# A change to a kernel

A Trainium2 kernel in raw Bass. Each change is traced through the code before it is run; then its result is given, and at the end why.

## The inputs

From the reference program:

~~~python
D_MODEL = 1024
BATCH = 1
SEQ = 2048
DEPTH = 2
CHUNK = 64
D_MIX = D_MODEL
HEAD_DIM = 64
ATT_WIDTH = D_MIX // 2
ATT_HEADS = ATT_WIDTH // HEAD_DIM
ATT_KV_HEADS = ATT_HEADS // 4
ATT_GROUP = ATT_HEADS // ATT_KV_HEADS
KV_WIDTH = ATT_KV_HEADS * HEAD_DIM
WINDOW = 128
WINDOW_CHUNKS = WINDOW // CHUNK
POOL_WIDTH = D_MIX // 4
POOL_WINDOWS = (2, 4, 8, 16)
POOL_GROUPS = len(POOL_WINDOWS)
POOL_GROUP_DIM = POOL_WIDTH // POOL_GROUPS
RET_WIDTH = D_MIX // 4
RET_HEADS = RET_WIDTH // HEAD_DIM
ROPE_BASE = 10000.0
IN_SIZES = (ATT_WIDTH, KV_WIDTH, KV_WIDTH, POOL_WIDTH, RET_WIDTH, RET_WIDTH, RET_WIDTH, RET_WIDTH)
D_IN = sum(IN_SIZES)
IN_SPLITS = [int(s) for s in np.cumsum(IN_SIZES)[:-1]]
N_EXPERTS = 32
N_EXPERT_GROUPS = 8
EXPERTS_PER_GROUP = N_EXPERTS // N_EXPERT_GROUPS
TOP_K = 2
D_EXPERT = D_MODEL // 2
EPS = 1e-6
kernel_name = "hybrid_swa_pool_retention_grouped_moe"
_drawn_inputs = setup_inputs
def setup_inputs(seed: int = 0) -> dict:
    key = jax.random.key(seed)
    ks = jax.random.split(key, 16)
    f32 = jnp.float32
    n = lambda k, shape, sc: jax.random.normal(k, shape, f32) * sc
    return {
        "x": n(ks[0], (BATCH, SEQ, D_MODEL), 1.0),
        "norm_mix": 1.0 + n(ks[1], (DEPTH, D_MODEL), 0.1),
        "w_in": n(ks[2], (DEPTH, D_MODEL, D_IN), D_MODEL ** -0.5),
        "q_norm": 1.0 + n(ks[3], (DEPTH, HEAD_DIM), 0.1),
        "k_norm": 1.0 + n(ks[4], (DEPTH, HEAD_DIM), 0.1),
        "sinks": n(ks[5], (DEPTH, ATT_HEADS), 0.5),
        "pool_w": n(ks[6], (DEPTH, POOL_GROUPS, POOL_GROUP_DIM, POOL_GROUP_DIM), POOL_GROUP_DIM ** -0.5),
        "pool_scale": 1.0 + n(ks[7], (DEPTH, POOL_WIDTH), 0.1),
        "w_out": n(ks[8], (DEPTH, D_MIX, D_MODEL), 0.5 * D_MIX ** -0.5),
        "norm_ffn": 1.0 + n(ks[9], (DEPTH, D_MODEL), 0.1),
        "router_w": n(ks[10], (D_MODEL, N_EXPERTS), D_MODEL ** -0.5),
        "router_b": n(ks[11], (N_EXPERTS,), 0.01),
        "w_gate": n(ks[12], (DEPTH, N_EXPERTS, D_MODEL, D_EXPERT), D_MODEL ** -0.5),
        "w_up": n(ks[13], (DEPTH, N_EXPERTS, D_MODEL, D_EXPERT), D_MODEL ** -0.5),
        "w_down": n(ks[14], (DEPTH, N_EXPERTS, D_EXPERT, D_MODEL), 0.5 * D_EXPERT ** -0.5),
    }
def setup_inputs(seed=0):
    import zlib
    import numpy as np
    out = dict(_drawn_inputs(seed))
    spreads = {}
    factors = {'sinks': 6.636}
    for name, (base, spread) in spreads.items():
        noise = np.random.default_rng([zlib.crc32(name.encode()), seed]).standard_normal(out[name].shape)
        drawn = base * np.exp(spread * noise) if base else spread * noise
        out[name] = __import__('jax').numpy.asarray(drawn.astype(out[name].dtype))
    for name, factor in factors.items():
        out[name] = (out[name] * factor).astype(out[name].dtype)
    return out
~~~

## The kernel

This version passes the check below. Parts that the changes do not touch are left out, as marked.

~~~python
from contextlib import ExitStack
import numpy as np
import concourse.bass as bass
from concourse import mybir
P = 128
SEQ, D, DEPTH = 2048, 1024, 2
TILES = SEQ // P
DC = D // P
DIN = 2048
HD = 64
QW, KVW, UW, RW = 512, 128, 256, 256
Q0, K0, V0 = 0, QW, QW + KVW
# ... lines 13 to 15 left out
NE, DE = 32, 512
FC = DE // P
NT = 168
WIDTHS = (NT,) * 6 + (160,) * 2 + (155,) * 2 + (150,) * 3 + (140,) * 3 + (135,) * 8 + (P,) * 8
GROUPS = tuple(-(-w // 32) for w in WIDTHS)
TURN_GROUPS = sum(GROUPS)
GATHERS = (0,) + GROUPS[1:]
LANE_GATHERS = tuple(sum(GATHERS[b::2]) for b in range(2))
REST = WIDTHS[0] - P
GMAX = max(GROUPS)
PIECE = D // 4
ROUNDS = -(-SEQ // NT)
STRIDE = ROUNDS * NT
PADS = 512
EPS = 1e-6
BIG = 1e30
# ... lines 32 to 37 left out
ALU = mybir.AluOpType
ACT = mybir.ActivationFunctionType
X = mybir.AxisListType.X
CONSTS = {}
# ... lines 42 to 49 stand in the diff
def constant_arrays():
    c = np.zeros((P, NCONST), np.float64)
    def put(name, a):
        at, n = CONSTS[name]
        c[:, at:at + n] = np.asarray(a, np.float64).reshape(P, n)
    i, j = np.arange(P)[:, None], np.arange(P)[None, :]
    put("ident", i == j)
    put("before", i < j)
    put("ones", np.ones((P, P)))
    put("causal", i <= j)
    cur, first, prev = (np.zeros((P, 4, P)) for _ in range(3))
    for n, w in enumerate(WINDOWS):
        band = (j - i >= 0) & (j - i < w)
        cur[:, n] = band / w - (i == j)
        first[:, n] = band / np.minimum(j + 1, w) - (i == j)
        prev[:, n] = (j + P - i < w) / w
    put("pool_cur", cur)
    put("pool_first", first)
    put("pool_prev", prev)
    gamma = 1.0 - 2.0 ** (-5.0 - np.arange(4))
    g = np.zeros((2, 64, 2))
    for h in range(4):
        g[h % 2, :, h // 2] = gamma[h] ** P
# ... lines 73 to 79 stand in the diff
    put("place32", np.tile(np.arange(32), (P, 1)))
# ... lines 81 to 86 stand in the diff
    ang = (np.arange(SEQ, dtype=np.float32)[:, None] * freq[None, :]).astype(np.float64)
    at = (np.arange(SEQ) % P + 1)[:, None]
    scale = np.concatenate([gamma[None] ** at, gamma[None] ** -at * HD ** -0.5], 1)
    rot = np.stack([np.cos(ang), np.sin(ang)], 1)[:, :, None, :] * scale[:, None, :, None]
    pads = np.zeros((NE * STRIDE, 2), np.int32)
    pads[:, 0] = 4 * (SEQ + np.arange(NE * STRIDE) % (PADS // 2))
    return {"consts": c.astype(np.float32), "rot": rot.reshape(SEQ, 512).astype(np.float32),
            "pads": pads}
def by_quarters(a, axis):
    n = a.ndim - axis - 1
    a = a.reshape(a.shape[:axis] + (4, DC, 32) + a.shape[axis + 1:])
    return a.swapaxes(axis + 1, axis + 2).reshape(a.shape[:axis] + (D,) + a.shape[a.ndim - n:])
def by_chunks(a):
    return a.reshape(a.shape[:-1] + (4, DC, 32)).swapaxes(-3, -2).reshape(a.shape)
def small_parameters(norm_mix, norm_ffn, q_norm, k_norm, sinks, pool_w, pool_scale, router_w, router_b):
    both = lambda a: np.concatenate([a, a], 1)[:, :, None]
    per_chunk = lambda a: a.reshape(DEPTH, -1, P).transpose(0, 2, 1)
    heads = sinks.reshape(DEPTH, 2, 2, 2).transpose(0, 2, 3, 1)
    heads = np.broadcast_to(heads[:, :, None, :, :, None], (DEPTH, 2, 64, 2, 2, 2)).reshape(DEPTH, P, 8)
    maps = np.zeros((DEPTH, 2, 64, 2, 2, 64), pool_w.dtype)
    for g in range(4):
        maps[:, g % 2, :, g // 2, g % 2] = pool_w[:, g]
    maps = maps.reshape(DEPTH, P, 2 * P)
    router = np.broadcast_to(router_w.reshape(DC, P, NE).transpose(1, 0, 2).reshape(1, P, DC * NE), (DEPTH, P, DC * NE))
# ... lines 111 to 114 left out
def program(nc, x, small, w_in, w_out, w_gate, w_up, w_down, consts_d, rot_d, pads_d, out):
    hrows = nc.dram_tensor("hrows", (SEQ + PADS, D), F32).ap()
    table = nc.dram_tensor("table", (NE * STRIDE, 2), I32).ap()
    hpieces, opieces = (t.rearrange("t (a c) -> (t a) c", a=4) for t in (hrows, out))
    with ExitStack() as ctx:
        def sb(name, cols, dt=F32):
            return ctx.enter_context(nc.sbuf_tensor(name, [P, cols], dt))
        def sem(name):
            return ctx.enter_context(nc.semaphore(name))
        bank = [ctx.enter_context(nc.psum_tensor(f"bank{i}", [P, 512], F32)) for i in range(8)]
        bA, bB, bC, bD, bE, bF, bIP0, bIP1 = bank
        bIP = [bIP0, bIP1]
        cst = sb("cst", NCONST)
        def const(name, p0=0, p1=P):
            at, n = CONSTS[name]
            return cst[p0:p1, at:at + n]
        ident, before, ones, causal = (const(n) for n in ("ident", "before", "ones", "causal"))
# ... lines 132 to 139 left out
        gmix8, gffn = par[:, 0:8], par[:, 8:16]
# ... lines 141 to 143 left out
        rw = par[:, 284:540].rearrange("p (d e) -> p d e", d=DC)
# ... lines 145 to 149 left out
        tab = sb("tab", NE * GMAX * 2, I32)[:, :].rearrange("p (i g c) -> p i g c", i=NE, g=GMAX)
        quarter = sb("quarter", GMAX, I32)
        tab0 = sb("tab0", 4, I32)[:, :].rearrange("p (k c) -> p k c", k=2)
        row0 = sb("row0", 2, I32)
        order = sb("order", 32, I32)
        stat = sb("stat", 64)
        rf = [stat[:, 62 + k:63 + k] for k in range(2)]
        newton = sb("newton", 48)
        tok = sb("tok", 2)
        arena = sb("arena", ARENA)
        used = {"mix": 0, "moe": 0}
        def part(phase, n):
            at = used[phase]
            used[phase] = at + n
            assert used[phase] <= ARENA, used
            return arena[:, at:at + n]
        xf, xq = part("mix", D), part("mix", D)
        xr = [part("mix", D) for _ in range(2)]
        xT, hT = (part("mix", D).rearrange("p (d n) -> p d n", d=DC) for _ in range(2))
# ... lines 169 to 174 stand in the diff
        rt = [part("mix", 512).rearrange("p (n h d) -> p n h d", n=2, h=8) for _ in range(2)]
        qT = part("mix", 512).rearrange("p (g c j n) -> p g c j n", g=2, c=2, j=2)
        kTr = part("mix", 512).rearrange("p (g c r n) -> p g c r n", g=2, c=2, r=2)
        rT = part("mix", 512).rearrange("p (j n) -> p j n", j=4)
        pr = part("mix", 1024).rearrange("p (a g n) -> p a g n", a=2, g=4)
        prT = part("mix", 1024).rearrange("p (a g n) -> p a g n", a=2, g=4)
        v0w = [part("mix", 128) for _ in range(2)]
        upv = [part("mix", 256) for _ in range(2)]
        iT = part("mix", 512).rearrange("p (h n) -> p h n", h=4)
        dT = part("mix", 256).rearrange("p (j n) -> p j n", j=2)
        logits4 = dT[:, 0]
        state = [part("mix", 128).rearrange("p (j e) -> p j e", j=2) for _ in range(2)]
        kv = part("mix", 128).rearrange("p (j e) -> p j e", j=2)
        ysq, z = (part("mix", 256).rearrange("p (a j e) -> p a j e", a=2, j=2) for _ in range(2))
        yc = part("mix", 256)
# ... lines 190 to 196 stand in the diff
        slotf = part("mix", 2)
        sloti = [sb(f"sloti{b}", 2, I32) for b in range(2)]
        pay = [sb(f"pay{b}", 4, I32) for b in range(2)]
        xg, ysb = ([part("moe", GMAX * PIECE) for _ in range(2)] for _ in range(2))
        xT_all = [part("moe", DC * 32 * GMAX) for _ in range(2)]
        sgm_all, hTm_all = (part("moe", FC * NT) for _ in range(2))
        rows0 = [xg[0][:, 0:D], ysb[0][0:REST, 0:D]]
        piece = part("moe", NE * GMAX).bitcast(I32).rearrange("p (i g) -> p i g", i=NE)
        consts_full, pad_rows = sem("consts_full"), sem("pad_rows")
        par_full, wout_full = sem("par_full"), sem("wout_full")
        win_full = [sem(f"win_full{n}") for n in range(4)]
        xr_full, rt_full = ([sem(f"{n}_full{b}") for b in range(2)] for n in ("xr", "rt"))
# ... lines 209 to 215 stand in the diff
        pe_rows0, xT_part = sem("pe_rows0"), sem("xT_part")
        sumsq_f, rf_ready, hT_ready = sem("sumsq_f"), sem("rf_ready"), sem("hT_ready")
        proj_psum, proj_ready = sem("proj_psum"), sem("proj_ready")
        qk_ready, rope_ready, pe_qkrT = sem("qk_ready"), sem("rope_ready"), sem("pe_qkrT")
        qkT_ready, rT_ready, pe_scores = sem("qkT_ready"), sem("rT_ready"), sem("pe_scores")
        neg_max, exp_done, probs_ready = sem("neg_max"), sem("exp_done"), sem("probs_ready")
        inner_ready, pe_h2T, h2T_ready, pe_router = sem("inner_ready"), sem("pe_h2T"), sem("h2T_ready"), sem("pe_router")
        pe_ykv, kvd_read, ysq_ready, z_ready = sem("pe_ykv"), sem("kvd_read"), sem("ysq_ready"), sem("z_ready")
        exp_gate, silu_ready, yc_ready = sem("exp_gate"), sem("silu_ready"), sem("yc_ready")
        pe_pT, pT_ready, pe_lin, pool_ready = sem("pe_pT"), sem("pT_ready"), sem("pe_lin"), sem("pool_ready")
# ... lines 226 to 232 stand in the diff
        passed = sem("passed")
        slots_free = sem("slots_free")
        rounds_ready, keys_ready, pe_order = sem("rounds_ready"), sem("keys_ready"), sem("pe_order")
        gu_done, down_done = sem("gu_done"), sem("down_done")
        x_turned, xT_ready = sem("x_turned"), sem("xT_ready")
        y_turned, y_scaled = sem("y_turned"), sem("y_scaled")
        silu_done, hid_ready = sem("silu_done"), sem("hid_ready")
        x_adds = sem("x_adds")
# ... lines 241 to 247 left out
        def xT_at(b, w):
            return xT_all[b].rearrange("p (n w) -> p n w", n=DC)[:, :, 0:w]
        def windows(tile, at, n, stride, w):
            g = -(-w // 32)
            step = w // g
            first = tile[:, at:at + 32]
# ... lines 254 to 259 stand in the diff
            e.wait_ge(s, value)
            e.sem_inc(passed, 1)
        def steps(e, run):
            run(0, 0, True, False, False)
# ... lines 264 to 273 left out
        def experts(run):
            for i in range(NE):
                run(i, i // 2, i % 2, WIDTHS[i])
# ... lines 277 to 286 left out
        def _(e):
# ... lines 288 to 290 left out
            with e.Fori(0, DEPTH) as l:
                h0 = e.snap(halves)
                def load_x(dst, full, t):
                    with e.If(l == 0):
                        e.dma_start(dst, x[rows(t), :]).then_inc(full, 16)
                    with e.Else():
                        e.dma_start(dst, out[rows(t), :]).then_inc(full, 16)
                def load_par():
                    e.dma_start(par[:, :], small[bass.ds(l, 1)].rearrange("o p n -> p (o n)")).then_inc(par_full, 16)
# ... lines 300 to 334 left out
                def step(s, b, front, back, tail):
                    t0 = l * TILES + s
                    if tail:
                        wait_alone(e, h2n_ready, t0 - 1)
# ... lines 339 to 342 left out
                    if front:
# ... lines 344 to 351 left out
                        if tail:
                            wait_alone(e, x_stored, (t0 - 1) * 16)
                            wait_alone(e, pe_h2T, t0 - 1)
                        load_x(xr[b], xr_full[b], s)
                    if front and not back:
                        rest()
                    if back:
                        wait_alone(e, x_new, t0 * 2)
                        e.dma_start(out[rows(s - 1), :], xr[1 - b]).then_inc(x_stored, 16)
                def load_weights(i, b, n=None):
                    for g in range(2):
                        for k, w in enumerate((w_gate, w_up)):
                            src = w[bass.ds(l, 1), bass.ds(i, 1), :, :].rearrange("o u (p d) f -> p (o u d) f", d=DC)
                            e.dma_start(wexp[:, b, g, k * 2048:(k + 1) * 2048].rearrange("p (d f) -> p d f", d=4),
                                        src[:, 4 * g:4 * g + 4, :]).then_inc(w_full[g][b], 16)
                    if n is not None:
                        wait_alone(e, down_done, n + 1)
                    for k in range(2):
                        src = w_down[bass.ds(l, 1), bass.ds(i, 1), k * 256:(k + 1) * 256, :]
# ... lines 371 to 376 stand in the diff
                wait_alone(e, slots_written, (l + 1) * TILES * 32)
                load_table0(0)
                R = read_rounds(e, l)
                with e.Fori(0, R) as r:
                    h = e.snap(halves)
# ... lines 382 to 404 stand in the diff
            e.wait_ge(x_stored, DEPTH * TILES * 16)
            e.wait_ge(h_stored, DEPTH * TILES * 16)
            e.wait_ge(table_clear, DEPTH * 16)
            e.wait_ge(pad_rows, PADS // P * 32)
        @block.gpsimd
        def _(e):
# ... lines 411 to 417 left out
            e.memset(tab, 0)
            e.memset(tab0, 0)
            e.tensor_copy(quarter[:, :], const("quarter"))
            e.drain()
            e.tensor_copy(tab[:, :, :, 0], const("spare").unsqueeze(1).to_broadcast([P, NE, GMAX]))
# ... lines 423 to 427 left out
            with e.Fori(0, DEPTH) as l:
                def step(s, b, front, back, tail):
# ... lines 430 to 436 left out
                    if front:
# ... lines 438 to 454 left out
                        if back:
# ... lines 456 to 462 left out
                    if tail:
                        wait_alone(e, slots_ready, t0 - 1)
                        for k in range(2):
                            e.indirect_dma_start(
                                table, bass.IndirectOffsetOnAxis(ap=sloti[b][:, k:k + 1].bitcast(U32), axis=0),
# ... lines 468 to 472 left out
                wait_alone(e, h_stored, (l + 1) * TILES * 16)
                wait_alone(e, x_stored, (l + 1) * TILES * 16)
                e.wait_ge(pad_rows, PADS // P * 32)
# ... lines 476 to 481 stand in the diff
                        e.drain()
                        for k, n in enumerate((P, REST)):
                            e.indirect_dma_start(rows0[k], None, hrows, bass.IndirectOffsetOnAxis(
                                ap=row0[0:n, k:k + 1].bitcast(U32), axis=0)).then_inc(rows0_in[k], 16)
# ... lines 486 to 503 stand in the diff
                                ap=piece[:, i, g:g + 1].bitcast(U32), axis=0), ysb[b][:, g * PIECE:(g + 1) * PIECE], None,
                                compute_op=ALU.add).then_inc(added, 16)
                        wait_alone(e, added, (turn * TURN_GROUPS + groups_to(i + 1)) * 16)
                        e.nop().then_inc(x_adds, 1)
                    def expert(i, half, b, w):
                        gather(i, b, w)
                        if i >= 2:
                            add(i - 2, b, WIDTHS[i - 2])
                    experts(expert)
                    for i in (NE - 2, NE - 1):
                        add(i, i % 2, WIDTHS[i])
                    e.reg_add(halves, halves, NE // 2)
                    e.reg_add(turns, turns, 1)
        @block.scalar
        def _(e):
# ... lines 519 to 523 left out
            with e.Fori(0, DEPTH) as l:
                e.wait_ge(par_full, (l + 1) * 16)
                def sumsq_front(s, b):
                    e.wait_ge(xf_full, (l * TILES + s + 1) * 16)
                    a(squares, xf, ACT.Square, accum_out=stat[:, 0:1]).then_inc(sumsq_f, 1)
                sumsq_front(0, 0)
                def step(s, b, front, back, tail):
                    t0 = l * TILES + s
                    o = 1 - b
                    if back:
                        e.wait_ge(pe_qkrT, t0)
                        for g in range(2):
                            a(qT[:, g].rearrange("p c j n -> p j c n"),
                              bC[:, 256 * g:256 * g + 256].rearrange("p (j c n) -> p j c n", j=2, c=2), ACT.Copy, scale=qgs[:, 0:1])
                        a(kTr[:, :, :, o], bD[:, 0:256].rearrange("p (g c n) -> p g c n", g=2, c=2), ACT.Copy,
# ... lines 539 to 541 left out
                    if front:
# ... lines 543 to 547 left out
                        a(proj[b][:, 0:512], bIP0[:, :], ACT.Copy, scale=rf[b]).then_inc(proj_ready, 1)
                    if back:
                        e.wait_ge(neg_max, t0)
                        for k in range(2):
                            for g in range(4):
                                n = 4 * k + g
                                a(pr[:, k, g], (bC, bD)[k][:, g * P:(g + 1) * P], ACT.Exp, bias=stat[:, 16 + n:17 + n],
                                  scale=1.0, accum_out=stat[:, 24 + n:25 + n])
                        a(stat[:, 40:48], stat[:, 32:40], ACT.Exp).then_inc(exp_done, 1)
                    if front:
# ... lines 558 to 566 stand in the diff
                        e.wait_ge(pe_ykv, t0)
                        for k in range(2):
                            a(ysq[:, k], (bE, bF)[k][:, 256:384].rearrange("p (h e) -> p h e", h=2), ACT.Square)
                        e.drain().then_inc(ysq_ready, 1)
                    if front:
                        e.wait_ge(proj_psum, t0 * 4 + 3)
                        a(proj[b][:, 1024:1536], bIP0[:, :], ACT.Copy, scale=rf[b]).then_inc(proj_ready, 1)
                    if back:
                        e.wait_ge(pe_pT, t0)
                        for k in range(2):
                            a(prT[:, k].rearrange("p g n -> p (g n)"), (bC, bD)[k][:, :], ACT.Copy)
                        e.drain().then_inc(pT_ready, 1)
                        e.wait_ge(pe_lin, t0)
                        for j in range(2):
                            a(mixT[:, 4 + j], bB[:, j * P:(j + 1) * P], ACT.Copy, scale=pscale[:, j:j + 1])
                        e.drain().then_inc(pool_ready, 1)
                    if front:
                        e.wait_ge(proj_psum, t0 * 4 + 4)
                        a(proj[b][:, 1536:2048], bIP1[:, :], ACT.Copy, scale=rf[b]).then_inc(proj_ready, 1)
                    if back:
                        e.wait_ge(pe_pv, t0)
                        a(mixT[:, 0:4].rearrange("p j n -> p (j n)"), bF[:, :], ACT.Copy).then_inc(attn_ready, 1)
                        e.wait_ge(x_new, t0 * 2)
                        a(squares, xr[o], ACT.Square, accum_out=stat[:, 4:5]).then_inc(sumsq_2, 1)
                steps(e, step)
                R = read_rounds(e, l)
                with e.Fori(0, R):
                    h = e.snap(halves)
                    turn = e.snap(turns)
                    w0 = WIDTHS[0]
                    e.wait_ge(pe_rows0, turn + 1)
                    for d in range(4, DC):
# ... lines 599 to 604 stand in the diff
                            a(y, y, ACT.Copy, scale=tab[:, i, g, 1:2].bitcast(F32)).then_inc(y_scaled, 1)
                    def expert(i, half, b, w):
                        n = h * 2 + i
                        sgm = at_width(sgm_all, w)
# ... lines 609 to 616 left out
                    y_scale(NE - 1, 1)
                    e.reg_add(halves, halves, NE // 2)
                    e.reg_add(turns, turns, 1)
        @block.vector
        def _(e):
# ... lines 622 to 631 left out
            def rstd(dst, src, n):
                w = dst.shape[1]
                val, y, t = newton[:, 0:w], newton[:, 16:16 + w], newton[:, 32:32 + w]
                v.tensor_scalar(val, src, 1.0 / n, EPS, ALU.mult, ALU.add)
# ... lines 636 to 638 left out
                v.tensor_scalar(y.bitcast(I32), t.bitcast(I32), -1.0, float(0x5f3759df), ALU.mult, ALU.add)
                e.drain()
                for k in range(3):
# ... lines 642 to 645 left out
                    v.scalar_tensor_tensor(out=dst if k == 2 else y, in0=t, scalar=1.5, in1=y, op0=ALU.add, op1=ALU.mult)
                    e.drain()
            def bc(ap, shape):
                return ap.to_broadcast(shape)
            def norm_front(l, s, b):
                e.wait_ge(sumsq_f, l * TILES + s + 1)
                rstd(rf[b], stat[:, 0:1], D)
                e.nop().then_inc(rf_ready, 1)
# ... lines 654 to 659 stand in the diff
                e.drain()
                def xT_of(s):
                    e.wait_ge(xq_full, (l * TILES + s + 1) * 64)
                    v.transpose(xT.rearrange("p d (g n) -> p g d n", g=4), xq)
                    e.drain().then_inc(xq_turned, 1)
                def hT_of(s):
                    v.tensor_tensor(hT, xT, bc(gmix8.unsqueeze(2), [P, DC, P]), ALU.mult).then_inc(hT_ready, 1)
                e.wait_ge(x_adds, e.snap(halves) * 2 + 1)
                xT_of(0)
                hT_of(0)
                norm_front(l, 0, 0)
                def norm_2(s, o):
# ... lines 672 to 678 stand in the diff
                        e.wait_ge(h_stored, (t0 - 1) * 16)
                    v.tensor_scalar(h2n, xr[o], stat[:, 5:6], None, ALU.mult).then_inc(h2n_ready, 1)
                def step(s, b, front, back, tail):
                    t0 = l * TILES + s
                    o = 1 - b
                    if back:
                        e.wait_ge(pe_qkrT, t0)
                        v.tensor_copy(rT.rearrange("p j n -> p (j n)"), bE[:, :]).then_inc(rT_ready, 1)
                    if back:
                        e.wait_ge(pe_scores, t0)
                        for k in range(2):
                            v.tensor_tensor(iT.rearrange("p (j a) n -> p a j n", a=2)[:, k],
                                            (bE, bF)[k][:, 0:256].rearrange("p (j n) -> p j n", j=2),
                                            bc(causal.unsqueeze(1), [P, 2, P]), ALU.mult)
# ... lines 693 to 697 left out
                        for k in range(2):
                            v.tensor_reduce(stat[:, 8 + 4 * k:12 + 4 * k], (bC, bD)[k][:, :].rearrange("p (g n) -> p g n", g=4),
                                            X, ALU.max)
                        e.drain()
                        v.tensor_tensor(stat[:, 8:16], stat[:, 8:16], sink, ALU.max)
                        e.drain()
                        v.tensor_scalar(stat[:, 16:24], stat[:, 8:16], -1.0, None, ALU.mult)
                        v.tensor_tensor(stat[:, 32:40], sink, stat[:, 8:16], ALU.subtract)
# ... lines 706 to 714 stand in the diff
                    if back:
                        e.wait_ge(exp_gate, t0)
                        v.tensor_scalar(eg, eg, 1.0, None, ALU.add)
                        e.drain()
# ... lines 719 to 722 left out
                        v.tensor_tensor(stat[:, 24:32], stat[:, 24:32], stat[:, 40:48], ALU.add)
                        e.drain()
                        v.reciprocal(stat[:, 24:32], stat[:, 24:32])
                        e.drain()
                        v.tensor_tensor(pr.rearrange("p a g n -> p (a g) n"), pr.rearrange("p a g n -> p (a g) n"),
                                        bc(stat[:, 24:32].unsqueeze(2), [P, 8, P]), ALU.mult).then_inc(probs_ready, 1)
                    if front and has_next(s):
                        norm_front(l, s + 1, o)
                        xT_of(s + 1)
                    if back:
                        e.wait_ge(pe_ykv, t0)
                        v.tensor_tensor(kv, bB[:, 0:128].rearrange("p (j e) -> p j e", j=2), state[o], ALU.add)
                        v.tensor_copy(dT, bB[:, 256:512].rearrange("p (j n) -> p j n", j=2))
                        e.drain().then_inc(kvd_read, 1)
                        v.tensor_tensor(state[b], kv, bc(const("gamma").unsqueeze(2), [P, 2, HD]), ALU.mult)
# ... lines 738 to 767 left out
                    if back:
                        for k in range(2):
# ... lines 770 to 773 left out
                            v.tensor_tensor(xr[o][:, cols], xr[o][:, cols], bIP[k][:, :], ALU.add).then_inc(x_new, 1)
                            if k == 0 and front and has_next(s):
# ... lines 776 to 778 left out
                        if front:
# ... lines 780 to 782 left out
                def first_of(vals, width, top, hot, rev):
                    v.tensor_reduce(top, vals, X, ALU.max)
                    e.drain()
                    v.scalar_tensor_tensor(out=r32[:, 0:width], in0=vals, scalar=top, in1=rev, op0=ALU.is_equal, op1=ALU.mult)
                    e.drain()
                    v.tensor_reduce(top, r32[:, 0:width], X, ALU.max)
                    e.drain()
                    v.tensor_scalar(hot, rev, top, None, ALU.is_equal)
                    e.drain()
                def route(l, s, b):
                    e.wait_ge(exp_router, l * TILES + s - 1)
                    v.tensor_scalar(es, es, 1.0, None, ALU.add)
                    e.drain()
                    v.reciprocal(sc, es)
# ... lines 797 to 825 stand in the diff
                    e.drain()
                    v.tensor_tensor(stat[:, 3:4], stat[:, 6:7], stat[:, 7:8], ALU.add)
                    e.drain()
                    v.reciprocal(stat[:, 3:4], stat[:, 3:4])
                    e.drain()
                def place(l, s, b):
                    t0 = l * TILES + s
                    e.wait_ge(slots_free, t0 - 1)
                    v.tensor_scalar(pay[b][:, :].bitcast(F32).rearrange("p (k c) -> p k c", k=2)[:, :, 1], stat[:, 6:8],
# ... lines 835 to 841 stand in the diff
                    v.tensor_tensor(base[:, :], bE[:, 416:448], base[:, :], ALU.add)
                    v.tensor_tensor_reduce(junk, oh1, slots, 1.0, 0.0, ALU.mult, ALU.add, slotf[:, 0:1])
                    e.drain()
# ... lines 845 to 850 stand in the diff
                v.tensor_tensor(base[:, :], base[:, :], const("slot0"), ALU.subtract)
                e.drain()
                v.scalar_tensor_tensor(out=keys[:, :], in0=base[:, :], scalar=32.0, in1=const("keys"), op0=ALU.mult, op1=ALU.add)
                e.drain()
                v.tensor_tensor_reduce(junk, keys[:, :], ident[:, 0:32], 1.0, 0.0, ALU.mult, ALU.add, ranks[:, 0:1])
                e.drain()
                v.tensor_scalar(junk, keys[:, :], ranks[:, 0:1], None, ALU.is_gt)
                e.drain()
                v.tensor_reduce(ranks[:, 1:2], junk, X, ALU.add)
                e.drain()
                for k, what in enumerate((ranks[:, 0:1], const("token"))):
                    v.scalar_tensor_tensor(out=hot_keys[:, 32 * k:32 * k + 32], in0=const("place32"), scalar=ranks[:, 1:2],
                                           in1=bc(what, [P, 32]), op0=ALU.is_equal, op1=ALU.mult)
                e.drain().then_inc(keys_ready, 1)
                e.wait_ge(pe_order, l + 1)
                v.tensor_copy(order[:, :], bB[:, 32:64])
                v.tensor_scalar(junk, bB[:, 0:32], 1.0 / 32, None, ALU.mult)
                e.drain()
                v.tensor_tensor(junk, junk, const("per_width"), ALU.mult)
                e.drain()
                v.tensor_tensor(junk, junk, const("offset"), ALU.subtract)
                e.drain()
                v.tensor_reduce(count[:, 0:1], junk, X, ALU.max)
                e.drain()
                v.tensor_scalar(junk[:, 0:ROUNDS], const("thr"), count[:, 0:1], None, ALU.is_lt)
# ... lines 876 to 880 left out
                with e.Fori(0, R):
                    h = e.snap(halves)
                    turn = e.snap(turns)
                    def x_in(i, n, b, w):
                        xT = xT_at(b, w)
                        e.wait_ge(gathered[b], (turn * LANE_GATHERS[b] + lane_gathers_to(i)) * 16)
# ... lines 887 to 894 left out
                        v.tensor_tensor(xT, xT, bc(gffn8.unsqueeze(2), [P, DC, w]), ALU.mult).then_inc(xT_ready, 1)
# ... lines 896 to 906 left out
                    e.wait_ge(pe_rows0, turn + 1)
                    v.tensor_tensor(xT0[:, 0:4, 0:P], bA[:, :].rearrange("p (d n) -> p d n", d=4),
                                    bc(gffn8[:, 0:4].unsqueeze(2), [P, 4, P]), ALU.mult)
                    v.tensor_tensor(xT0[:, :, P:], bF[:, 0:DC * REST].rearrange("p (d n) -> p d n", d=DC),
                                    bc(gffn8.unsqueeze(2), [P, DC, REST]), ALU.mult).then_inc(xT_ready, 1)
# ... lines 912 to 931 left out
        def _(e):
# ... lines 933 to 940 left out
            with e.Fori(0, DEPTH) as l:
                e.wait_ge(y_turned, e.snap(halves) * 2 + 1)
                e.wait_ge(par_full, (l + 1) * 16)
                def step(s, b, front, back, tail):
# ... lines 945 to 964 left out
                    def rank(t0):
                        e.wait_ge(picks_ready, t0 - 1)
                        mm(bE[:, 384:416], before, pick, start=True, stop=True)
                        mm(bE[:, 416:448], ones, pick, start=True, stop=True).then_inc(pe_rank, 1)
# ... lines 969 to 987 left out
                    if back:
                        e.wait_ge(qkT_ready, t0)
                        for g in range(2):
                            for c in range(2):
                                for a in range(2):
# ... lines 993 to 996 left out
                                    if c == 0:
                                        f = kTr[ph, g].rearrange("p c r n -> p (c r) n")
                                        keys = f[:, o:4 - o:3 - 2 * o]
                                    else:
                                        keys = kTr[ph, g, :, o]
                                    mm(dst[:, at:at + P].rearrange("p (c n) -> p c n", c=2), q, keys, start=True, stop=True)
# ... lines 1003 to 1015 left out
                    if tail:
                        e.wait_ge(x_new, (t0 - 1) * 2)
                        for d in range(DC):
                            i = tr((bA, bB)[d // 4][:, (d % 4) * P:(d % 4) * P + P], xr[b][:, d * P:(d + 1) * P])
                        i.then_inc(pe_h2T, 1)
# ... lines 1021 to 1026 stand in the diff
                    chunk(2, (0, 4))
                    if tail:
                        e.wait_ge(parts_read, t0 - 1)
                        mm(bA[:, 256:288], logits4, const("fold"), start=True, stop=True).then_inc(pe_router, 1)
                    if back:
                        u = proj[o][:, U0:U0 + UW]
                        rv = proj[o][:, RV0:RV0 + RW]
                        for h in range(4):
                            ph = slice(64 * (h % 2), 64 * (h % 2) + 64)
                            mm(bB[ph, 64 * (h // 2):64 * (h // 2) + 64], rk[:, 256 + 64 * h:320 + 64 * h],
                               rv[:, 64 * h:64 * h + 64], start=True, stop=True)
                        for j in range(2):
                            for last in ((False,) if first else (False, True)):
                                for g in (2 * j, 2 * j + 1):
                                    ph = slice(64 * (g % 2), 64 * (g % 2) + 64)
                                    dst = bB[ph, 256 + P * j:256 + P * j + P]
# ... lines 1043 to 1105 left out
                mm(bB[:, 0:64], ones, hot_keys[:, :], start=True, stop=True).then_inc(pe_order, 1)
# ... lines 1107 to 1109 left out
                with e.Fori(0, R):
                    h = e.snap(halves)
                    turn = e.snap(turns)
                    e.wait_ge(y_turned, h * 2 + 1)
                    for k, n in enumerate((P, REST)):
                        wait_alone(e, rows0_in[k], turn * 16 + 16)
# ... lines 1116 to 1126 left out
                    def expert(i, half, b, w):
# ... lines 1128 to 1130 left out
                        if i == 0:
                            wait_alone(e, xT_part, turn + 1)
# ... lines 1133 to 1165 left out
    arrays.update((name, by_quarters(inputs[name], 2)) for name in ("w_gate", "w_up"))
# ... lines 1167 to 1175 left out
~~~

## The check

Each version is built for the chip and then run in the instruction-level simulator with its race detector on. The run must end, and the outputs must be finite and agree with the reference within bounds. A version can fail by a data race, a semaphore race, a deadlock, NaN or inf, wrong values, a read of memory that it has not written, or a refusal by the build. The simulator fills memory that was never written with NaN and refuses most reads of bytes that still belong to an earlier tile. The race detector takes semaphore waits and drains, with what follows from them, as order. Queue order serves between TensorE's matmuls and transposes, except in the row-tile case below; on another engine it does not order a compute instruction's write after an earlier compute instruction's read, whatever the distance. It also counts as data races, when nothing orders them, two engines on one PSUM bank and 32-partition quadrant, reads included; two matmuls from different row tiles of one tiling mode into one bank and quadrant; and two Pool instructions in which different Q7 cores both read or both write the same 16 partitions, the cores being counted from each operand's start partition. A wait on an engine's compute instruction covers its earlier compute instructions. Most reads of SBUF or PSUM bytes last written under another tensor's name are refused, padding included.

## Change 1, to the kernel above

~~~diff
--- before.py
+++ after.py
@@ -42,8 +42,8 @@
 _at = 0
 for _name, _n in (("ident", P), ("before", P), ("ones", P), ("causal", P), ("pool_cur", 4 * P),
                   ("pool_first", 4 * P), ("pool_prev", 4 * P), ("gamma", 2), ("fold", 32), ("rev8", 8),
-                  ("rev32", 32), ("slot0", 32), ("thr", ROUNDS), ("token", 1), ("keys", 32), ("place32", 32),
-                  ("per_width", 32), ("offset", 32), ("quarter", GMAX), ("spare", GMAX)):
+                  ("slot0", 32), ("thr", ROUNDS), ("token", 1), ("keys", 32), ("place32", 32),
+                  ("per_width", 32), ("offset", 32), ("quarter", GMAX), ("spare", GMAX), ("ahead", 16)):
     CONSTS[_name] = (_at, _n)
     _at += _n
 NCONST = _at
@@ -73,7 +73,6 @@
     put("fold", i % 32 == np.arange(32)[None, :])
     put("gamma", g)
     put("rev8", np.tile(8 - np.arange(8), (P, 1)))
-    put("rev32", np.tile(32 - np.arange(32), (P, 1)))
     put("slot0", np.tile(STRIDE * np.arange(NE), (P, 1)))
     put("thr", np.tile(np.arange(ROUNDS), (P, 1)))
     put("keys", np.tile(32 - np.arange(32) + FIRST * 32 * (np.arange(32) == 0), (P, 1)))
@@ -81,6 +80,7 @@
     put("per_width", np.tile(1.0 / np.array(WIDTHS), (P, 1)))
     put("offset", np.tile((1.015 + FIRST * (np.arange(32) == 0)) / np.array(WIDTHS), (P, 1)))
     put("token", i)
+    put("ahead", np.tile((np.arange(4)[None, :] < np.arange(4)[:, None]).reshape(1, 16), (P, 1)))
     put("quarter", np.tile(i // 32, (1, GMAX)))
     put("spare", 4 * (SEQ + PADS // 2 + 32 * np.arange(GMAX)[None, :] + i % 32))
     freq = (1.0 / (10000.0 ** (np.arange(32) / 32.0)).astype(np.float32)).astype(np.float32)
@@ -169,6 +169,7 @@
         proj = [part("mix", DIN) for _ in range(2)]
         h2n, h2T = part("mix", D), part("mix", D).rearrange("p (d n) -> p d n", d=DC)
         sq, qn, kn = part("mix", 640), part("mix", 512), part("mix", 256)
+        rivals = sq[:, 0:256].rearrange("p (g j k) -> p g j k", g=8, j=4)
         keys, hot_keys, ranks, count = sq[:, 0:32], sq[:, 32:96], sq[:, 96:98], sq[:, 98:102]
         rk = part("mix", 512)
         rtmp = part("mix", 1024).rearrange("p (n h d) -> p n h d", n=4, h=8)
@@ -190,7 +191,7 @@
         squares = part("mix", 512).bitcast(mybir.dt.bfloat16)
         eg, sg = part("mix", 256), part("mix", 256)
         mixT = part("mix", D).rearrange("p (d n) -> p d n", d=DC)
-        es, sc, bi, mb, mb2 = (part("mix", 32) for _ in range(5))
+        es, sc, bi, losses = (part("mix", 32) for _ in range(4))
         r32, oh1, oh2, pick, slots, junk = (part("mix", 32) for _ in range(6))
         g2, g2n = part("mix", 16).rearrange("p (g k) -> p g k", g=8), part("mix", 16).rearrange("p (g k) -> p g k", g=8)
         g8 = [part("mix", 8) for _ in range(6)]
@@ -209,7 +210,7 @@
         xf_full, xq_full, xq_turned = sem("xf_full"), sem("xq_full"), sem("xq_turned")
         x_stored, h_stored, table_clear = sem("x_stored"), sem("h_stored"), sem("table_clear")
         w_full = [[sem(f"w_full{g}{b}") for b in range(2)] for g in range(3)]
-        tab_full = [sem(f"tab_full{b}") for b in range(2)]
+        tab_full = [sem(f"tab_full{j}") for j in range(4)]
         slots_written, added = sem("slots_written"), sem("added")
         gathered = [sem(f"gathered{b}") for b in range(2)]
         tab0_in, tabq_in, rows0_in = sem("tab0_in"), sem("tabq_in"), [sem(f"rows0_in{k}") for k in range(2)]
@@ -226,7 +227,7 @@
         pe_ycT, ycT_ready, pe_pv, attn_ready = sem("pe_ycT"), sem("ycT_ready"), sem("pe_pv"), sem("attn_ready")
         vw_ready = sem("vw_ready")
         pe_oproj, x_new = sem("pe_oproj"), sem("x_new")
-        pe_parts, sumsq_2, h2n_ready = sem("pe_parts"), sem("sumsq_2"), sem("h2n_ready")
+        pe_parts, h2T_half, r2_ready, sumsq_2, h2n_ready = sem("pe_parts"), sem("h2T_half"), sem("r2_ready"), sem("sumsq_2"), sem("h2n_ready")
         parts_read, exp_router, picks_ready, pe_rank = sem("parts_read"), sem("exp_router"), sem("picks_ready"), sem("pe_rank")
         rank_read = sem("rank_read")
         slots_ready = sem("slots_ready")
@@ -254,6 +255,8 @@
             return bass.AP(first.tensor, first.offset, [first.ap[0], [stride, n], [step, g], [1, 32]])
         def groups_to(i):
             return sum(GROUPS[:i])
+        def tables_to(i):
+            return sum(1 for k in range(1, i + 1) if k % 4 == i % 4)
         def lane_gathers_to(i):
             return sum(GATHERS[i % 2:i + 1:2])
         def wait_alone(e, s, value):
@@ -371,6 +374,11 @@
                         e.dma_start(wexp[:, b, 2, k * 2048:(k + 1) * 2048].rearrange("p (f c) -> p f c", f=2),
                                     src.rearrange("o u (f p) c -> p (o u f) c", p=P)).then_inc(w_full[2][b], 16)
                 steps(e, step)
+                def load_table(i, slot, full):
+                    w, g = WIDTHS[i], GROUPS[i]
+                    for a in range(4):
+                        e.dma_start(tab[32 * a:32 * a + w // g, i, 0:g, :], table[bass.ds(slot, w), :].rearrange(
+                            "(g s) c -> s g c", g=g)).then_inc(full, 16)
                 def load_table0(slot):
                     e.dma_start(tab0[:, 0], table[bass.ds(slot, P), :]).then_inc(tab0_in, 16)
                     e.dma_start(tab0[0:REST, 1], table[bass.ds(slot + P, REST), :]).then_inc(tab0_in, 16)
@@ -382,23 +390,22 @@
                     wait_alone(e, x_adds, h * 2 + 1)
                     def expert(i, half, b, w):
                         n = h * 2 + i
-                        index = i if i == 0 else e.value_load(order[0:1, i:i + 1], min_val=0, max_val=NE - 1)
-                        slot = e.snap(index * STRIDE + r * w)
+                        slot = e.snap(r * w)
                         wait_alone(e, gu_done, n * 2 + 2)
-                        g = GROUPS[i]
                         if i == 0:
                             with e.If(r > 0):
                                 load_table0(slot)
-                        for a in range(4):
-                            e.dma_start(tab[32 * a:32 * a + w // g, i, 0:g, :], table[bass.ds(slot, w), :].rearrange(
-                                "(g s) c -> s g c", g=g)).then_inc(tab_full[b] if i else tabq_in, 16)
+                        if i < NE - 1:
+                            following = e.value_load(order[0:1, i + 1:i + 2], min_val=0, max_val=NE - 1)
+                            load_table(i + 1, e.snap(following * STRIDE + r * WIDTHS[i + 1]), tab_full[(i + 1) % 4])
                         if i == 0:
+                            load_table(0, slot, tabq_in)
                             with e.If(r > 0):
                                 wait_alone(e, down_done, n + 1)
                                 load_weights(i, b)
                             wait_alone(e, x_turned, h * 2 + 1)
                         else:
-                            load_weights(index, b, n)
+                            load_weights(e.value_load(order[0:1, i:i + 1], min_val=0, max_val=NE - 1), b, n)
                     experts(expert)
                     e.reg_add(halves, halves, NE // 2)
             wait_alone(e, x_adds, e.snap(halves) * 2 + 1)
@@ -476,6 +483,9 @@
                 with e.Fori(0, R):
                     h = e.snap(halves)
                     turn = e.snap(turns)
+                    def pieces(i):
+                        e.tensor_tensor(piece[:, i, 0:GROUPS[i]], tab[:, i, 0:GROUPS[i], 0], quarter[:, 0:GROUPS[i]], ALU.add)
+                        e.drain()
                     def gather_rows(turn):
                         wait_alone(e, tab0_in, turn * 32 + 32)
                         e.tensor_scalar(row0[:, :], tab0[:, :, 0], 0.25, None, ALU.mult)
@@ -486,18 +496,18 @@
                     def gather(i, b, w):
                         if i == 0:
                             gather_rows(turn)
-                        if i == 0:
-                            wait_alone(e, tabq_in, turn * 64 + 64)
-                        else:
-                            wait_alone(e, tab_full[b], turn * (NE // 2 - 1 + b) * 64 + (i // 2 + b) * 64)
-                        e.tensor_tensor(piece[:, i, 0:GROUPS[i]], tab[:, i, 0:GROUPS[i], 0], quarter[:, 0:GROUPS[i]], ALU.add)
-                        e.drain()
+                            return
+                        wait_alone(e, tab_full[i % 4], (turn * tables_to(NE - 4 + i % 4) + tables_to(i)) * 64)
+                        pieces(i)
                         if i >= 2:
                             wait_alone(e, x_turned, h * 2 + i - 1)
                         for g in range(GATHERS[i]):
                             e.indirect_dma_start(xg[b][:, g * PIECE:(g + 1) * PIECE], None, hpieces, bass.IndirectOffsetOnAxis(
                                 ap=piece[:, i, g:g + 1].bitcast(U32), axis=0)).then_inc(gathered[b], 16)
                     def add(i, b, w):
+                        if i == 0:
+                            wait_alone(e, tabq_in, turn * 64 + 64)
+                            pieces(0)
                         for g in range(GROUPS[i]):
                             wait_alone(e, y_scaled, turn * TURN_GROUPS + groups_to(i) + g + 1)
                             e.indirect_dma_start(opieces, bass.IndirectOffsetOnAxis(
@@ -558,9 +568,12 @@
                         e.wait_ge(proj_psum, t0 * 4 + 2)
                         a(proj[b][:, 512:1024], bIP1[:, :], ACT.Copy, scale=rf[b]).then_inc(proj_ready, 1)
                     if tail:
+                        if not (front or back):
+                            e.wait_ge(pe_h2T, t0 - 1)
+                            a(h2T[:, 4:8], bB[:, :].rearrange("p (d n) -> p d n", d=4), ACT.Copy).then_inc(h2T_half, 1)
                         e.wait_ge(pe_parts, t0 - 1)
                         a(logits4, bA[:, 0:P], ACT.Copy).then_inc(parts_read, 1)
-                        e.wait_ge(h2n_ready, t0 - 1)
+                        e.wait_ge(r2_ready, t0 - 1)
                         e.wait_ge(pe_router, t0 - 1)
                         a(es, bA[:, 256:288], ACT.Exp, scale=stat[:, 1:2]).then_inc(exp_router, 1)
                     if back:
@@ -599,6 +612,8 @@
                         a(xT_at(0, w0)[:, d, 0:P], bB[:, (d - 4) * P:(d - 3) * P], ACT.Copy, scale=gffn8[:, d:d + 1])
                     e.drain().then_inc(xT_part, 1)
                     def y_scale(i, b):
+                        if i == 0:
+                            wait_alone(e, tabq_in, turn * 64 + 64)
                         e.wait_ge(y_turned, h * 2 + i + 2)
                         for g in range(GROUPS[i]):
                             y = ysb[b][:, g * PIECE:(g + 1) * PIECE]
@@ -654,6 +669,7 @@
             e.wait_ge(consts_full, 16)
             with e.Fori(0, DEPTH) as l:
                 e.wait_ge(par_full, (l + 1) * 16)
+                v.tensor_tensor(rw, rw, bc(gffn.unsqueeze(2), [P, DC, NE]), ALU.mult)
                 v.tensor_scalar(qgs[:, :], qg, HD ** -0.5, None, ALU.mult)
                 v.tensor_copy(base[:, :], const("slot0"))
                 v.memset(state[0], 0.0)
@@ -672,7 +688,7 @@
                     t0 = l * TILES + s
                     e.wait_ge(sumsq_2, t0)
                     rstd(stat[:, 5:6], stat[:, 4:5], D)
-                    v.tensor_scalar(stat[:, 1:2], stat[:, 5:6], -1.0, None, ALU.mult)
+                    v.tensor_scalar(stat[:, 1:2], stat[:, 5:6], -1.0, None, ALU.mult).then_inc(r2_ready, 1)
                     if isinstance(s, int) and s == 1:
                         e.wait_ge(pad_rows, PADS // P * 32)
                     else:
@@ -706,9 +722,8 @@
                         e.drain().then_inc(neg_max, 1)
                     if tail:
                         e.wait_ge(pe_h2T, t0 - 1)
-                        for k in range(2):
-                            v.tensor_tensor(h2T[:, 4 * k:4 * k + 4], (bA, bB)[k][:, :].rearrange("p (d n) -> p d n", d=4),
-                                            bc(gffn[:, 4 * k:4 * k + 4].unsqueeze(2), [P, 4, P]), ALU.mult)
+                        for k in range(2 if front or back else 1):
+                            v.tensor_copy(h2T[:, 4 * k:4 * k + 4], (bA, bB)[k][:, :].rearrange("p (d n) -> p d n", d=4))
                         e.drain().then_inc(h2T_ready, 1)
                         if not (front or back):
                             norm_2(TILES, 1 - TILES % 2)
@@ -797,29 +812,34 @@
                     e.drain()
                     v.tensor_tensor(bi, sc, rb, ALU.add)
                     e.drain()
+                    of4 = bi.rearrange("p (g k) -> p g k", g=8)
+                    other, own = bc(of4.unsqueeze(2), [P, 8, 4, 4]), bc(of4.unsqueeze(3), [P, 8, 4, 4])
                     b4 = bi.rearrange("p (g k j) -> p g k j", g=8, k=2)
                     v.tensor_tensor(g2, b4[:, :, :, 0], b4[:, :, :, 1], ALU.max)
                     v.tensor_tensor(g2n, b4[:, :, :, 0], b4[:, :, :, 1], ALU.min)
+                    v.tensor_tensor(rivals[:, :, :, 4:8], other, own, ALU.is_equal)
                     e.drain()
                     v.tensor_tensor(g8[0], g2[:, :, 0], g2[:, :, 1], ALU.max)
                     v.tensor_tensor(g8[1], g2[:, :, 0], g2[:, :, 1], ALU.min)
                     v.tensor_tensor(g8[2], g2n[:, :, 0], g2n[:, :, 1], ALU.max)
+                    v.tensor_tensor(rivals[:, :, :, 0:4], other, own, ALU.is_gt)
                     e.drain()
                     v.tensor_tensor(g8[1], g8[1], g8[2], ALU.max)
+                    v.tensor_tensor(rivals[:, :, :, 4:8], rivals[:, :, :, 4:8],
+                                    bc(const("ahead").rearrange("p (j k) -> p j k", j=4).unsqueeze(1), [P, 8, 4, 4]), ALU.mult)
                     e.drain()
                     v.tensor_tensor(g8[0], g8[0], g8[1], ALU.add)
+                    v.tensor_reduce(losses, rivals.rearrange("p g j k -> p (g j) k"), X, ALU.add)
                     e.drain()
                     first_of(g8[0], 8, stat[:, 2:3], g8[3], const("rev8"))
-                    v.tensor_scalar(g8[4], g8[3], 1.0, BIG, ALU.subtract, ALU.mult)
-                    e.drain()
-                    v.tensor_tensor(mb.rearrange("p (g k) -> p g k", g=8), bi.rearrange("p (g k) -> p g k", g=8),
-                                    bc(g8[4].unsqueeze(2), [P, 8, 4]), ALU.add)
-                    e.drain()
-                    first_of(mb, 32, stat[:, 2:3], oh1, const("rev32"))
-                    v.scalar_tensor_tensor(out=mb2, in0=oh1, scalar=-BIG, in1=mb, op0=ALU.mult, op1=ALU.add)
-                    e.drain()
-                    first_of(mb2, 32, stat[:, 2:3], oh2, const("rev32"))
-                    v.tensor_tensor(pick, oh1, oh2, ALU.add).then_inc(picks_ready, 1)
+                    hot = bc(g8[3].unsqueeze(2), [P, 8, 4])
+                    by_group = lambda t: t.rearrange("p (g k) -> p g k", g=8)
+                    v.scalar_tensor_tensor(out=by_group(pick), in0=by_group(losses), scalar=2.0, in1=hot,
+                                           op0=ALU.is_lt, op1=ALU.mult).then_inc(picks_ready, 1)
+                    for k, oh in enumerate((oh1, oh2)):
+                        v.scalar_tensor_tensor(out=by_group(oh), in0=by_group(losses), scalar=float(k), in1=hot,
+                                               op0=ALU.is_equal, op1=ALU.mult)
+                    e.drain()
                     v.tensor_tensor_reduce(junk, oh1, sc, 1.0, 0.0, ALU.mult, ALU.add, stat[:, 6:7])
                     e.drain()
                     v.tensor_tensor_reduce(junk, oh2, sc, 1.0, 0.0, ALU.mult, ALU.add, stat[:, 7:8])
@@ -835,7 +855,6 @@
                                     stat[:, 3:4], None, ALU.mult)
                     v.tensor_copy(pay[b][:, :].rearrange("p (k c) -> p k c", k=2)[:, :, 0], tok[:, :])
                     e.drain()
-                    v.tensor_scalar(tok[:, :], tok[:, :], float(4 * P), None, ALU.add)
                     e.wait_ge(pe_rank, t0 - 1)
                     v.tensor_tensor(slots, bE[:, 384:416], base[:, :], ALU.add)
                     e.drain()
@@ -845,6 +864,7 @@
                     v.tensor_tensor_reduce(junk, oh2, slots, 1.0, 0.0, ALU.mult, ALU.add, slotf[:, 1:2])
                     e.drain().then_inc(rank_read, 1)
                     v.tensor_copy(sloti[b][:, :], slotf).then_inc(slots_ready, 1)
+                    v.tensor_scalar(tok[:, :], tok[:, :], float(4 * P), None, ALU.add)
                 v.tensor_scalar(tok[:, :], bc(const("token"), [P, 2]), 4.0, None, ALU.mult)
                 e.drain()
                 steps(e, step)
@@ -1021,6 +1041,8 @@
                     chunk(1)
                     if tail:
                         e.wait_ge(h2T_ready, t0 - 1)
+                        if not (front or back):
+                            e.wait_ge(h2T_half, l + 1)
                         for d in range(DC):
                             i = mm(bA[32 * (d % 4):32 * (d % 4) + 32, 0:P], rw[:, d], h2T[:, d], start=(d < 4), stop=(d >= 4))
                         i.then_inc(pe_parts, 1)
~~~

### Trace

1. Inventory, in diff order.
 - Constants: `rev32` (32 columns) goes, `ahead` (16 columns) comes.
 - Arena: `rivals` is a view of `sq[:, 0:256]`; `mb` and `mb2` give way to `losses`.
 - Semaphores: `tab_full` grows from 2 to 4; `h2T_half` and `r2_ready` are new. `tables_to` is a new helper.
 - Sync engine: the table of expert i+1 is loaded at expert i; table 0 follows table 1.
 - Pool: `pieces`; `gather(0)` returns early; `add(0)` waits on `tabq_in`.
 - Scalar: copies half of `h2T` from `bB` in the last tail, waits on `r2_ready`, and waits on `tabq_in` in `y_scale(0)`.
 - Vector: `rw` is scaled in place by `gffn`, `h2T` becomes a plain copy, top-2 is done by counting losses, and the `tok` add moves.
 - PE: waits on `h2T_half` in the last tail.

2. `tab_full` counts. A table is four DMAs of 16, so 64. Lane 0 holds i = 4, 8, ..., 28, which is 7 tables per turn; lanes 1, 2 and 3 hold 8 each. The wait uses `turn * tables_to(NE - 4 + i % 4) + tables_to(i)`: `tables_to(28)` = 7 and `tables_to(29)` = `tables_to(30)` = `tables_to(31)` = 8. For turn 0, i = 1 waits 64, i = 5 waits 128, i = 31 waits 512. For turn 1, i = 4 waits (7+1)*64 = 512, after 448 from turn 0. Every figure matches the DMAs issued: sync runs i+1 from 1 to 31, and table 0 goes to `tabq_in`.

3. Can increments for table i+4 meet the Pool wait for table i? Table i+4 is issued at sync expert i+3, behind `wait_alone(e, gu_done, n * 2 + 2)`. The PE lines that increment `gu_done` are left out. Before the change, weights of expert i reused buffer b behind this same wait, so it must cover the gate/up work of expert i-2. At expert i+3 that is expert i+1, whose rows come from `gather(i+1)`, behind Pool's wait for table i in program order. With two semaphores the early load would have had less room; four leave the order intact. At a turn's end, `wait_alone(e, x_adds, h * 2 + 1)` needs every add of the last turn, so every table wait has passed.

4. Is `tab[:, i+1]` overwritten while still read? Its readers in the previous turn are `pieces(i+1)` and `y_scale(i+1)`. Both precede that expert's add, and `x_adds` collects all of the adds before sync's first load. Loads for i+1 touch bytes disjoint from those of expert i. `order[0:1, i + 1:i + 2]` is read no earlier than the `read_rounds` call, which comes after DVE wrote `order`, several drains before the rounds.

5. Table 0. `gather(0)` formerly waited on `tabq_in`, so `y_scale(0)` got its order through the chain of gathers. With that wait removed, who orders scalar's read of `tab[:, 0, g, 1:2]`? The new `wait_alone(e, tabq_in, turn * 64 + 64)` inside `y_scale` does. Pool gets its order in `add(0)`, before `pieces(0)`, which ends in a drain ahead of the scatter that reads `piece[:, 0]`. The gather count `GATHERS[0]` is 0, so the early return drops no DMA. The next 64 increments come only after `x_adds`, hence after both waits. Sync issues table 0 before it waits on `x_turned`, and nothing that this load needs depends on `y_scale(0)`: no cycle.

6. Register use on sync: each expert now does up to two `value_load`s and two `snap`s. The register allocator's limits are not printed; this remains a small unknown.

7. `r2_ready` replaces `h2n_ready` on scalar. Each `norm_2` increments it once, as it does `h2n_ready`, so `t0 - 1` stays the right count. The increment sits on the write of `stat[:, 1:2]` itself, the only operand that the Exp needs from there. Does scalar lose another guard? Its later write of `stat[:, 4:5]` must follow `rstd`'s read, which precedes the increment on DVE. The next `norm_2` rewrites `stat[:, 1:2]` after `sumsq_2`, which scalar increments after its Exp. The `h2n` buffer itself is guarded by `h_stored` on DVE and `h2n_ready` on sync.

8. Last tail, s = 17, t0-1 = 16(l+1). DVE copies `h2T[:, 0:4]` from `bA` and scalar copies `h2T[:, 4:8]` from `bB`, each after `pe_h2T`. These are different banks, so no two engines meet in one bank and quadrant. The old readers of `h2T` are PE matmuls issued before the transposes whose completion raises `pe_h2T`. PE then waits on `h2T_ready` and `h2T_half` at l+1; one increment per layer agrees. Later PE writes to `bB` come behind that wait. Scalar waits only on PE in this step before this copy, and the `x_new` count that PE's transposes wait for comes from DVE's step before, which does not depend on this copy, so there is no circular wait with DVE.

9. Scaling of `rw`. `v.tensor_tensor(rw, rw, bc(gffn...))` follows the wait on `par_full`; a drain follows before the layer's first tiles. PE reads `rw` only behind `h2T_ready`, a later DVE instruction. Since `par` is reloaded each layer, the scale is applied once per layer. Logits are sum(x*g*w), as before apart from rounding. The Trainium skill's VectorE page says a same-engine read after write is not safe by queue order alone; no DVE instruction printed reads `rw` back.

10. Routing values. `ahead[j,k]` = k<j, and `own` varies with j, `other` with k. So the loss count is the number of greater rivals plus equal ones with lower index. Four distinct ranks 0 to 3 result, even on ties. `losses < 2` times `hot` gives two picks; equality with 0 and 1 gives `oh1` and `oh2`, the former first and second maxima in the chosen group.
 Shapes: `rivals` is 8*4*8 = 256 columns, and (g j) merges, since 32 = 4*8. Each operand has three free dimensions.

11. Drains in `route`. `rivals[..., 4:8]` is written, then drained twice before its in-place multiply. `rivals[..., 0:4]` is written one drain before that, and the reduce follows another drain. `losses` is drained before `first_of`, whose own drains precede the use of `hot`. `oh1` and `oh2` drain before the reduces. `pick` is overwritten only after `place` waited on `pe_rank` for the previous tile.

12. Does `rivals` collide with other users of `sq`? The lines that fill `sq` for the q/k norm are left out. The printed `keys`, `hot_keys` and `count` in `sq` are all written by DVE after `steps`, and drains separate them from `route`. On the printed lines, no other engine touches `sq` during the tiles.

13. `tok` is now advanced after `slots_ready`. The copy into `pay` is drained before `slots_ready`, and the scatter reads `pay`, not `tok`. The next `place` reads `tok` after the many drains of `route`. Values are unchanged.

14. Weighing: no fault was found. The riskiest new access is scalar's read of `tab[:, 0]` without the old gather chain; `wait_alone(e, tabq_in, turn * 64 + 64)` closes it. What remains open is hidden use of `sq` and sync's registers. The forecast is that the version will pass.

Verdict before the run: it passes the check (chance of passing: 83 in 100).

### Result

The version passed the check. It also gave the right result on a Trainium2 chip.

## Why change 1 passed

A near version failed with a data race:

~~~text
RaceCondition: Single-core race (core 0)
READ(tab) without proper synchronization with prior op WRITE(tab) that updates tabq_in to 16, but this READ only waited on tabq_in >= 0. The prior op is SDMA packets on HWDGE queue of SP (qSPDynamicHW) engines 0,1,2,3,4,5,6,7,8,9,10,11,12,13 (#172 on engine 0).
Prior Instruction I-703 :  SP DMACopy out=[dt.int32@tab_set:[[384, 28], [2, 6], [1, 2]], R64[SP_bcreg0_lo:SP_bcreg0_hi]] in=[dt.int32@table_set:R[SP_tmp_701][[2, 28], [56, 6], [1, 2]], R64[SP_bcreg0_lo:SP_bcreg0_hi]] queue=qSPDynamicHW mode=Copy oob_is_err=True cce_op=AluOpType.bypass single_packet=False ant_dge_precooked=True  update:S[tabq_in]+=16
[cut]
~~~

From that version to this one:

~~~diff
--- before.py
+++ after.py
@@ -613,4 +613,6 @@
                     e.drain().then_inc(xT_part, 1)
                     def y_scale(i, b):
+                        if i == 0:
+                            wait_alone(e, tabq_in, turn * 64 + 64)
                         e.wait_ge(y_turned, h * 2 + i + 2)
                         for g in range(GROUPS[i]):
~~~

The easiest place to break was scalar's read of `tab[:, i, g, 1:2]` for i = 0. Table 0 arrives by four DMAs in `load_table(0, slot, tabq_in)`, each adding 16, so a turn adds 64. Sync now issues it after table 1. Pool's wait on `tabq_in` left `gather(0)` for `add(0)`, so Pool's gathers for expert 1, which come before `add(0)`, no longer imply that table 0 has landed. `wait_alone(e, tabq_in, turn * 64 + 64)` in `y_scale` restores the order.

The near version lacks just those two lines. Its message shows an unordered read of `tab` against the first DMA (`tabq_in` to 16), whose 28 partitions and 6 groups are table 0 (168 / 6 = 28). The reader is cut off, but the two lines that remove the fault are a wait in scalar's `y_scale(0)`, and Pool's `add(0)` has its own wait, so the reader is `y_scale(0)`.

Before the change, `gather(0)` waited on `tabq_in` ahead of every later gather, and that chain likely protected `y_scale(0)`; some of its lines are left out. Table 1's semaphore is no substitute, since table 1 is issued before table 0. The Trainium skill's DMA page says completion is not FIFO per issuing engine and that only the full count means the data has landed. The deciding rule, that a reader needs a wait for the DMA's full count or a chain that still covers it, fits that page and the message.

The trace in hindsight. Step 5 decided it: it asked who orders scalar's read once Pool's wait was moved, and found the new wait. The `tab_full` counts in step 2 recount correctly: 7, 8, 8 and 8 tables per turn.

Step 10 is false in "Each operand has three free dimensions": the reduce input `p (g j) k` has two (32 and 8), and the `by_group` operands have two (8 and 4).

Step 3's reading of `gu_done`, step 5's old chain of gathers, step 11's order of `place` and `route`, and step 12's view of `sq` rested partly on left-out lines. The pass settles step 6's register doubt for this build, and the check met no race on `sq`.

To carry over. When a wait on one engine is moved later or a load is issued later, list every other engine that reads the loaded bytes and had its order only through that wait. Each such reader needs its own wait for the DMA's full count or a chain that still covers it.
